# A change to a kernel

A Trainium2 kernel in Tile. Each change is traced through the code before it is run; then its result is given, and at the end why.

## The inputs

From the reference program:

~~~python
D_MODEL = 1024
BATCH = 1
SEQ = 256
DEPTH = 1
DEC_BATCH = 1
DEC_SEQ = 1024
PAST_LEN = 128
N_META = 16
GRID_W = 64
HEAD_DIM = 64
ATTN_WIDTH = D_MODEL // 2
N_Q_HEADS = ATTN_WIDTH // HEAD_DIM
N_KV_HEADS = N_Q_HEADS // 4
Q_PER_KV = N_Q_HEADS // N_KV_HEADS
KV_WIDTH = N_KV_HEADS * HEAD_DIM
FOURIER_WIDTH = D_MODEL // 2
N_FOURIER_GROUPS = 4
FOURIER_GROUP = FOURIER_WIDTH // N_FOURIER_GROUPS
D_FF = -(-(8 * D_MODEL) // (3 * 256)) * 256
IN_WIDTH = ATTN_WIDTH + 2 * KV_WIDTH + FOURIER_WIDTH + 2 * D_MODEL
ROPE_AXIS_DIM = HEAD_DIM // 2
ROPE_THETA = 10000.0
Q_BLOCK = 128
EPS = 1e-6
kernel_name = "hybrid_fnet_gqa_axial_rope_encoder"
_drawn_inputs = setup_inputs
def setup_inputs(seed: int = 0) -> dict:
    key = jax.random.key(seed)
    ks = jax.random.split(key, 14)
    def w(k, shape, fan_in, extra=1.0):
        return jax.random.normal(k, shape, jnp.float32) * (fan_in ** -0.5) * extra
    def gain(k, shape):
        return 1.0 + 0.02 * jax.random.normal(k, shape, jnp.float32)
    return {
        "x_prompt": jax.random.normal(ks[0], (BATCH, SEQ, D_MODEL), jnp.float32),
        "x_sample": jax.random.normal(ks[1], (DEC_BATCH, DEC_SEQ, D_MODEL), jnp.float32),
        "meta_tokens": jax.random.normal(ks[2], (N_META, D_MODEL), jnp.float32),
        "norm_mix_g": gain(ks[3], (DEPTH, D_MODEL)),
        "w_in": w(ks[4], (DEPTH, D_MODEL, IN_WIDTH), D_MODEL),
        "q_norm_g": gain(ks[5], (DEPTH, HEAD_DIM)),
        "k_norm_g": gain(ks[6], (DEPTH, HEAD_DIM)),
        "w_attn_o": w(ks[7], (DEPTH, ATTN_WIDTH, D_MODEL), ATTN_WIDTH),
        "w_four_o": w(ks[8], (DEPTH, FOURIER_WIDTH, D_MODEL), FOURIER_WIDTH),
        "w_out": w(ks[9], (DEPTH, D_MODEL, D_MODEL), D_MODEL),
        "norm_ffn_g": gain(ks[10], (DEPTH, D_MODEL)),
        "w_ffn_in": w(ks[11], (DEPTH, D_MODEL, 2 * D_FF), D_MODEL),
        "w_ffn_out": w(ks[12], (DEPTH, D_FF, D_MODEL), D_FF),
        "final_norm_g": gain(ks[13], (D_MODEL,)),
    }
def setup_inputs(seed=0):
    import zlib
    import numpy as np
    out = dict(_drawn_inputs(seed))
    spreads = {}
    factors = {'norm_mix_g': 6.827,
     'q_norm_g': 8.0,
     'k_norm_g': 8.0,
     'norm_ffn_g': 4.168,
     'final_norm_g': 2.739}
    for name, (base, spread) in spreads.items():
        noise = np.random.default_rng([zlib.crc32(name.encode()), seed]).standard_normal(out[name].shape)
        drawn = base * np.exp(spread * noise) if base else spread * noise
        out[name] = __import__('jax').numpy.asarray(drawn.astype(out[name].dtype))
    for name, factor in factors.items():
        out[name] = (out[name] * factor).astype(out[name].dtype)
    return out
~~~

## The kernel

This version passes the check below. Parts that the changes do not touch are left out, as marked.

~~~python
from collections import deque
import numpy as np
import concourse.bacc as bacc
import concourse.bass as bass
import concourse.tile as tile
from concourse import mybir
F32 = mybir.dt.float32
F32R = mybir.dt.float32r
AF = mybir.ActivationFunctionType
ALU = mybir.AluOpType
AX = mybir.AxisListType
PSUM = bass.MemoryType.PSUM
# ... lines 13 to 16 left out
N_META = 16
# ... lines 18 to 20 left out
NKV = 2
# ... lines 22 to 25 left out
SEQ_P = 256
LS = SEQ_S + N_META
LP = SEQ_P + N_META
SCALE = HD ** -0.5
CH_N = (512, 512, 256)
# ... lines 31 to 41 left out
QSTART = 22
KVSTART = 60
# ... lines 44 to 55 left out
class Slots:
# ... lines 57 to 64 left out
    def get(self, name, dtype=F32, where=""):
        best = []
        if self.free:
            best.append((self.free[0][0] + (1 << 30) * (where == "t"), 2, None))
        if where != "s":
            for i, (dt, _, parts) in self.open.items():
                if dt == dtype and parts:
                    best.append((parts[0][0], 0, i))
            if self.free3:
                best.append((self.free3[0][0] + (1 << 29), 1, None))
        _, kind, i = min(best, key=lambda b: b[:2])
        if kind == 2:
            i = self.free.popleft()[1]
            return Slot(("s", i), self.tile(f"slot{i}", 1, dtype, name))
        if kind == 1:
            when, i = self.free3.popleft()
            self.open[i] = dtype, self.tile(f"three{i}", 3, dtype, name), deque((when, j) for j in range(3))
        _, t, parts = self.open[i]
        j = parts.popleft()[1]
        return Slot(("p", i, j), t[:, j * SLOT : (j + 1) * SLOT])
# ... lines 85 to 87 left out
    def put(self, *slots):
        for s in slots:
            self.clock += 1
            kind, i = s.i[:2]
            if kind == "s":
                self.free.append((self.clock, i))
            elif kind == "t":
                self.free3.append((self.clock, i))
            else:
                parts = self.open[i][2]
                parts.append((self.clock, s.i[2]))
                if len(parts) == 3:
                    del self.open[i]
                    self.free3.append((self.clock, i))
# ... lines 102 to 108 left out
def f32(ap):
    return ap.bitcast(F32)
def run_all(gen):
    for _ in gen:
        pass
def weave(main, side, share):
    debt, live = 0.0, True
    for cost in main:
        debt += cost * share
        while live and debt > 0:
            try:
                debt -= next(side)
            except StopIteration:
                live = False
# ... lines 123 to 134 stand in the diff
        if self.live:
            run_all(self.gen)
def chain(*gens):
    for g in gens:
        yield from g
class Kernel:
    def __init__(self, tc, nc, a, o, pools):
        self.tc, self.nc, self.a, self.o = tc, nc, a, o
        self.const, self.small, self.dram, big = pools
        self.later = None
        self.sl = Slots(big, N_SLOTS, N_TRIPLES)
# ... lines 146 to 151 left out
        self.gates = [
            [self.dram.tile([P, n], F32, name=f"gate{u}_{i}") for i, n in enumerate(CH_N)]
# ... lines 154 to 158 left out
        self.a_d = [[self.dram.tile([512, n], F32, name=f"a_d{i}{x}") for x in range(2)] for i, n in enumerate(CH_N)]
        self.f_d = self.dram.tile([516, NL], F32, name="f_d")
        self.fo_d = [self.dram.tile([P, 1280], F32, name=f"fo_d{i}") for i in range(8)]
    def split(self, src, n, name, lo_engine=None, where=""):
        nc = self.nc
        hi, lo = self.sl.get(name + "h", F32R, where), self.sl.get(name + "l", F32R, where)
        nc.scalar.copy(hi[:, :n], src[:, :n])
        (lo_engine or nc.gpsimd).tensor_tensor(lo[:, :n], src[:, :n], f32(hi[:, :n]), op=ALU.subtract)
        return hi, lo
    def load_split(self, srcs, n, name, lo_engine=None, where=""):
        raw = self.sl.get(name, F32, where)
        self.nc.sync.dma_start(raw[:, :n], srcs)
        hi, lo = self.split(raw, n, name, lo_engine, where)
        self.sl.put(raw)
        return hi, lo
    def three(self, out, pairs, first=True, last=True):
        mm = self.nc.tensor.matmul
        n = len(pairs)
        for i, ((sh, slo), (mh, ml)) in enumerate(pairs):
            mm(out, sh, mh, start=first and i == 0, stop=False)
            mm(out, sh, ml, start=False, stop=False)
            mm(out, slo, mh, start=False, stop=last and i == n - 1)
    def rstd(self, ss, n, scale, eps, name):
# ... lines 182 to 184 left out
        nc.gpsimd.tensor_scalar(r[:p, 0, :n], ss, scale, eps, op0=ALU.mult, op1=ALU.add)
        nc.gpsimd.tensor_tensor(r[:p, 1, :n], r[:p, 0, :n], self.mhalf[:p, :n], op=ALU.pow)
        return r[:, 1, :]
    def norm(self, x, out, g, rows=P, name=""):
# ... lines 189 to 192 left out
        if g is None:
            nc.vector.tensor_scalar(out[:rows, :D], x[:rows, :D], r[:rows, 0:1], None, op0=ALU.mult)
            return
        nc.vector.scalar_tensor_tensor(
            out[:rows, :D], x[:rows, :D], r[:rows, 0:1], g[:rows, :D], op0=ALU.mult, op1=ALU.mult
# ... lines 198 to 212 left out
    def free_hT(self, t):
        self.sl.put(*t["hi"], *t["lo"])
# ... lines 215 to 219 left out
    def transpose_pair(self, hs, t, off, ps, name, tag="tr"):
# ... lines 221 to 231 left out
    def gained(self, t, ks, lo, hi, pt):
        n = hi - lo
        for part in range(2):
            for j, k in enumerate(ks):
# ... lines 236 to 239 left out
                else:
                    self.nc.vector.scalar_tensor_tensor(l, src, g, f32(h), op0=ALU.mult, op1=ALU.subtract)
    def stage_a(self, ps):
        nc, a, sl = self.nc, self.a, self.sl
        order = [(0, 0), (0, 256), (2, 0), (1, 0), (1, 256)]
        loaded = {}
        def load(i):
            if i >= len(order):
                return
            c, off = order[i]
            src = a["x_prompt"] if c == 2 else a["x_sample"]
            base = off if c == 2 else c * 512 + off
            xs = []
            for j in range(2):
                x = sl.get("x")
                nc.sync.dma_start(x[:, :D], src[base + j * P : base + (j + 1) * P, :])
                xs.append(x)
            loaded[i] = xs
        wf = []
        def load_w():
            if len(wf) < 4:
                wf.append(self.load_split(a["w_f"][len(wf)], D, "wf", nc.vector))
        E = mybir.EngineType
        self.hT = [None, None, None]
        self.fT = [sl.get(f"fT{g}") for g in range(4)]
        self.fTp = [sl.get(f"fTp{g}") for g in range(2)]
        def tiles(i):
            c, off = order[i]
            if self.hT[c] is None:
                self.hT[c] = self.new_hT(c, "hT", 272)
            hs = []
            for x in loaded.pop(i):
# ... lines 272 to 274 left out
                hs.append(h)
            run_all(self.transpose_pair(hs, self.hT[c], off, ps, f"x{i}"))
            sl.put(*hs)
        def meta():
            self.norm(xm, hm, None, N_META, "m")
            pt = ps.tile([P, 512], F32, tag="tr", name="mtr")
            for k in range(KD):
                nc.tensor.transpose(
                    pt[:, k * N_META : (k + 1) * N_META], hm[:N_META, k * P : (k + 1) * P], self.ident[:N_META, :N_META]
                )
            self.gained(self.hT[2], range(KD), 256, 272, pt)
            sl.put(xm, hm)
        def fgemm(c, lo, hi):
            n = hi - lo
            for g in range(4):
                wh, wl = wf[g]
                pf = ps.tile([P, 512], F32, tag="mm", name=f"f{c}_{g}")
                self.three(
                    pf[:, :n],
                    [
                        ((wh[:, k * P : (k + 1) * P], wl[:, k * P : (k + 1) * P]), self.hpair(self.hT[c], k, lo, hi))
# ... lines 296 to 298 left out
                if c < 2:
                    b = N_META + 512 * c + lo
                    nc.scalar.copy(self.fT[g][:, b : b + n], pf[:, :n])
                else:
                    b = (g % 2) * 272
                    fp = self.fTp[g // 2]
                    nc.scalar.copy(fp[:, b + N_META : b + 272], pf[:, :256])
                    nc.vector.tensor_copy(fp[:, b : b + N_META], pf[:, 256:272])
                    nc.vector.tensor_copy(self.fT[g][:, :N_META], pf[:, 256:272])
        load(0)
# ... lines 309 to 314 left out
        with self.tc.manual_schedule(engines={E.PE, E.Activation, E.DVE, E.Pool}):
            x0, x1 = loaded.pop(0)
# ... lines 317 to 319 left out
            nc.vector.scalar_tensor_tensor(
                h1[:, :D], x1[:, :D], 1.0, x1[:, :D], op0=ALU.mult, op1=ALU.mult, accum_out=ss[:, 1:2]
            )
            pg = ps.tile([P, 512], F32, tag="mm", name="gain")
            nc.tensor.transpose(pg[:, :KD], rows[:KD, :P], self.ident[:KD, :KD])
            nc.vector.tensor_copy(self.gcol[:], pg[:, :KD])
            for x, h, i in ((x0, h0, 0), (x1, h1, 1)):
                r = self.rstd(ss[:, i : i + 1], 1, 1.0 / D, EPS, f"x0{i}")
                nc.vector.tensor_scalar(h[:, :D], x[:, :D], r[:, 0:1], None, op0=ALU.mult)
            wf.append(self.split(raw, D, "wf"))
            sl.put(raw, x0, x1, rows)
            self.hT[0] = self.new_hT(0, "hT")
            run_all(self.transpose_pair([h0, h1], self.hT[0], 0, ps, "x0"))
            sl.put(h0, h1)
        load_w()
        load(1)
# ... lines 336 to 338 left out
        load(2)
        xm, hm = sl.get("xm"), sl.get("hm")
        nc.sync.dma_start(xm[:N_META, :D], a["meta_tokens"])
        fgemm(0, 0, 256)
        tiles(2)
        meta()
        load(3)
        fgemm(0, 256, 512)
        tiles(3)
        load(4)
        fgemm(2, 0, 272)
        tiles(4)
        fgemm(1, 0, 512)
# ... lines 352 to 360 stand in the diff
                raws[i] = sl.get("wg")
                nc.sync.dma_start(raws[i][:, :D], a["w_g"][order[i]])
        def need(i, half):
            if i >= len(order):
                return
            if half == 0:
                units[i] = sl.get("wgh", F32R), sl.get("wgl", F32R)
            hi, lo = units[i]
            s = slice(half * 512, (half + 1) * 512)
            nc.scalar.copy(hi[:, s], raws[i][:, s])
            lo_engine.tensor_tensor(lo[:, s], raws[i][:, s], f32(hi[:, s]), op=ALU.subtract)
            if half:
# ... lines 373 to 379 stand in the diff
                work()
            else:
                self.later.append(work)
        load(0)
        need(0, 0)
        need(0, 1)
        load(1)
# ... lines 387 to 394 stand in the diff
                for k in range(KD):
                    s = slice(k * P, (k + 1) * P)
                    self.three(
                        pg[:, :n], [((wh[:, s], wl[:, s]), self.hpair(self.hT[c], k, 0, n))], k == 0, k == KD - 1
                    )
                    if c == chunks[0] and k == 1:
                        do(lambda i=i: need(i + 1, 0))
                    if c == chunks[0] and k == 4:
                        do(lambda i=i: (need(i + 1, 1), load(i + 2)))
                    if k == KD - 1:
                        do(lambda u=u, c=c, n=n, pg=pg: out(u, c, n, pg))
                    yield 3 * n / 2.4
            sl.put(wh, wl)
    def fourier(self, ps):
        nc, a, sl = self.nc, self.a, self.sl
        E = [sl.get(f"fe{j}") for j in range(2)]
        O = [sl.get(f"fo{j}") for j in range(2)]
        Ep, Op = sl.get("fep"), sl.get("fop")
        def fold(src, b, L, e, eb, o, ob, eng):
            h = L // 2
            eng.tensor_tensor(
                e[:, eb + 1 : eb + h], src[:, b + 1 : b + h], src[:, b + L - 1 : b + h : -1], op=ALU.add
            )
            eng.tensor_tensor(
                o[:, ob + 1 : ob + h], src[:, b + 1 : b + h], src[:, b + L - 1 : b + h : -1], op=ALU.subtract
# ... lines 420 to 423 left out
        for g in range(4):
            b = (g % 2) * 521
            fold(self.fT[g], 0, LS, E[g // 2], b, O[g // 2], b, nc.vector)
            fold(self.fTp[g // 2], (g % 2) * 272, LP, Ep, g * 137, Op, g * 137, nc.vector)
# ... lines 428 to 431 left out
        def chan(seq):
# ... lines 433 to 436 left out
            for j in range(nt):
# ... lines 438 to 452 left out
                for base, w, src in ((0, 64, ev[:, :, :64]), (256, 1, ev[:, :, 64:65])):
                    hv = u.v(4, w, b + base)[:m]
                    lv = u.v(4, w, b + 260 + base)[:m]
                    nc.scalar.copy(hv, src)
                    nc.vector.tensor_tensor(lv, src, f32(hv), op=ALU.subtract)
                b = (j % 2) * 512
                u = uo[j // 2]
                nc.scalar.copy(u[:m, b : b + 256], po[:m, :256])
                nc.vector.tensor_tensor(u[:m, b + 256 : b + 512], po[:m, :256], f32(u[:m, b : b + 256]), op=ALU.subtract)
# ... lines 462 to 479 left out
        def u_of(kind, p, uu, j, m):
            if kind == "e":
                return u_e(uu, j, m, p, 0), u_e(uu, j, m, p, 1)
            if kind == "o":
                return u_o(uu, j, m, p, 0), u_o(uu, j, m, p, 1)
            return u_4(uu, j, m, 0), u_4(uu, j, m, 1)
        def store(kind, p, st, lo, n):
            row = {"e": p * P, "o": 256 + p * P, "4": 512}[kind]
            m = 4 if kind == "4" else P
            nc.sync.dma_start(self.f_d[row : row + m, lo : lo + n], st[:m, :n])
        ms = [P, 9]
        for kind, p in kinds:
            rows = 4 if kind == "4" else P
            pf = ps.tile([P, 512], F32, tag="mm", name=f"fp{kind}{p}")
            tb = 2 * NLP if kind == "o" else 0
            self.three(
                pf[:rows, :NLP],
                [
                    (u_of(kind, p, up, j, m), (tp[j][:m, tb : tb + NLP], tp[j][:m, tb + NLP : tb + 2 * NLP]))
# ... lines 499 to 501 left out
            st = self.small.tile([P, 512], F32, tag="stage", name=f"fps{kind}{p}")
            nc.vector.tensor_copy(st[:rows, :NLP], pf[:rows, :NLP])
            store(kind, p, st, NLS, NLP)
# ... lines 505 to 513 left out
        for i, (kind, p) in enumerate(kinds):
            if i == 1:
                tab("s")
            rows = 4 if kind == "4" else P
            tt = tabs["s" if kind == "o" else "c"]
            st = sl.get("fst")
            for half in range(2):
                pf = ps.tile([P, 512], F32, tag="mm", name=f"fs{kind}{p}{half}")
                b = half * 260
                self.three(
                    pf[:rows, :260],
                    [
                        (u_of(kind, p, us, j, m), (tt[j][:m, b : b + 260], tt[j][:m, 520 + b : 520 + b + 260]))
# ... lines 527 to 548 left out
        nc, sl = self.nc, self.sl
# ... lines 550 to 581 left out
    def kv_pass(self, ps):
        nc, a, sl = self.nc, self.a, self.sl
# ... lines 584 to 636 left out
    def q_pass(self, ps):
        nc, a, sl = self.nc, self.a, self.sl
# ... lines 639 to 642 left out
        for c, off, rows, t in self.TILES[:10]:
# ... lines 644 to 654 left out
            def post(t=t, qs=qs):
                qT = sl.get("qT")
                for half in range(2):
                    pt = ps.tile([P, 512], F32, tag="tr", name=f"qtr{t}{half}")
                    for i in range(4):
                        b = (half * 4 + i) * P
                        nc.tensor.transpose(pt[:, i * P : (i + 1) * P], f32(qs[:, b : b + P]), self.ident[:])
                    (nc.scalar.copy if half else nc.vector.tensor_copy)(qT[:, half * 512 : (half + 1) * 512], pt[:])
# ... lines 663 to 672 left out
    def attention(self, ps, tiles, tag_s, tag_v):
        nc, sl = self.nc, self.sl
        units = [(t, g) for t in tiles for g in range(NKV)]
# ... lines 676 to 682 left out
        class Second:
            def __init__(me, t, g, ps4, slots):
# ... lines 685 to 687 left out
                me.keys.append((self.V[10], N_META, n * P))
# ... lines 689 to 691 left out
            def turn(me):
# ... lines 693 to 697 left out
                nc.scalar.copy(pT[:rows, :512], pt[:rows, :])
                nc.vector.tensor_tensor(pT[:rows, 512:1024], pt[:rows, :], f32(pT[:rows, :512]), op=ALU.subtract)
                if len(late) == 2:
                    product()
                late.append((me, me.j, pT))
# ... lines 703 to 706 left out
        def product():
# ... lines 708 to 719 left out
            nc.scalar.copy(aos[:, :512], me.pv[:])
# ... lines 721 to 729 left out
        def turns(k):
            for me, ready in list(queue):
# ... lines 732 to 738 left out
        for i, (t, g) in enumerate(units):
            if g == 0:
                load_q(tiles.index(t) + 1)
            if t < 8:
                seq, L, cuts = "s", LS, (0, 264, 776, LS)
            else:
                seq, L, cuts = "p", LP, (0, LP)
            per = SLOT // L
            ps4, slots = [], []
            for h in range(4):
                hq = q[t][:, (4 * g + h) * P : (4 * g + h + 1) * P]
                if S is None or t < 8:
                    S = ps.tile([P, 1536], F32, tag=tag_s, name=f"S{t}{g}{h}")
                base = 248 if t < 8 else (4 * i + h) % 3 * 512
                for lo, hi in zip(cuts, cuts[1:]):
# ... lines 754 to 759 left out
                nc.vector.tensor_reduce(nb, S[:, base : base + L], axis=AX.X, op=ALU.max, negate=True)
# ... lines 761 to 763 left out
                if h % per == 0:
                    slots.append(sl.get("p"))
                p = slots[-1][:, (h % per) * L : (h % per + 1) * L]
                self.last_exp = nc.scalar.activation(p, S[:, base : base + L], AF.Exp, bias=nb, accum_out=total)
                yield "end" if i + 1 == len(units) else seq, 0, False
                def scale(p=p, rc=rc, total=total):
                    nc.vector.reciprocal(rc, total)
                    nc.vector.tensor_scalar(p, p, rc, None, op0=ALU.mult)
                ps4.append(p)
                turns(1)
                yield "end" if i + 1 == len(units) else seq, 0 if queue else 1000, True
                n += 1
            if g == NKV - 1:
                sl.put(q.pop(t))
                if t == tiles[-1]:
                    sl.put(*self.kv_slots[:6])
            queue.append((Second(t, g, ps4, slots), n + 1))
        scale()
        while queue:
            for half in range(2):
                turns(half)
                yield "drain", 0, True
            n += 1
        while late:
            product()
# ... lines 789 to 795 stand in the diff
            else:
                self.later.append(work)
        def load(i):
            if i < 8:
# ... lines 800 to 805 stand in the diff
            w = raws.pop(i)
            vec = nc.vector.tensor_tensor
            vec(w[:, :256], w[:, :256], w[:, 512:768], op=ALU.add)
            vec(w[:, 256:512], w[:, 768:1024], w[:, 256:512], op=ALU.subtract)
            u = units[i] = sl.get("wmf2", F32R)
            nc.scalar.copy(u[:, :512], w[:, :512])
            vec(u[:, 512:1024], w[:, :512], f32(u[:, :512]), op=ALU.subtract)
            sl.put(w)
        raw = [sl.get("fr") for _ in range(4)]
        for k, r in enumerate(raw):
            nc.sync.dma_start(r[:, :NL], self.f_d[k * P : (k + 1) * P, :])
        tails = [(sl.get("x64r"), sl.get("x64", F32R), self.f_d[512:516, :], NL, 32)]
        tails.append((sl.get("y64r"), sl.get("y64", F32R), a["w_64"], D, 64))
# ... lines 819 to 822 left out
        load(0)
        yield 0
        fh, fl = [], []
        def part(r):
            h, l = sl.get("fh", F32R), sl.get("fl", F32R)
            nc.scalar.copy(h[:, :NL], r[:, :NL])
            nc.gpsimd.tensor_tensor(l[:, :NL], r[:, :NL], f32(h[:, :NL]), op=ALU.subtract)
            sl.put(r)
            fh.append(h)
            fl.append(l)
        def tail(r, t, n, lo):
            for b in (0, 32, 64):
                nc.scalar.copy(t[b : b + 4, :n], r[b : b + 4, :n])
            x = slice(lo, lo + 4)
# ... lines 837 to 842 stand in the diff
        x64, y64 = tails[0][1], tails[1][1]
        for r in raw:
            do(lambda r=r: part(r))
        yield 1500
        for i in range(8):
            for half in range(2):
                c = slice(half * HL, (half + 1) * HL)
                pp = []
                for odd in range(2):
                    pm = self.mm[0].tile([P, 512], F32, tag=self.mm[1], name=f"fo{i}{half}{odd}")
                    if odd == 0:
                        nc.tensor.matmul(
                            pm[:, :HL], y64[:68, i * P : (i + 1) * P], x64[:68, c], start=True, stop=False
                        )
                    for k in range(2 * odd, 2 * odd + 2):
                        u = units[i]
                        w = u[:, k * P : (k + 1) * P], u[:, 512 + k * P : 512 + (k + 1) * P]
                        self.three(
                            pm[:, :HL], [(w, (fh[k][:, c], fl[k][:, c]))], odd == 1 and k == 2, k % 2 == 1
                        )
# ... lines 863 to 869 stand in the diff
                    nc.scalar.copy(st[:, 512 : 512 + HL], pp[1][:, :HL])
                    spans = [(1, HL, LS, 0, 0)]
                    if half:
                        spans = [(1 + HL, NLS - HL, LS, 0, 0), (1, NLP, LP, NLS - HL, SEQ_S)]
# ... lines 874 to 890 stand in the diff
        nc, sl = self.nc, self.sl
        n = CH_N[c]
        per = 1024 // n
        out = self.af[c] = []
        pieces = [(self.a_d[c], j) for j in range(4 // per)]
        loaded = {}
        def load(i):
            if i == len(pieces):
                return
            srcs, j = pieces[i]
            loaded[i] = [sl.get("af") for _ in srcs]
            for src, raw in zip(srcs, loaded[i]):
                nc.sync.dma_start(
                    raw.v(per, n), src[:][j * per * P : (j + 1) * per * P, :].rearrange("(k p) n -> p k n", p=P)
                )
        load(0)
        yield 1
        for i in range(len(pieces)):
            load(i + 1)
            raws = loaded.pop(i)
            if len(raws) == 2:
                r, x = (r[:, :1024] for r in raws)
                nc.vector.tensor_tensor(r, r, x, op=ALU.add)
            out.append(self.split(raws[0], 1024, "af", nc.vector, "t"))
            sl.put(*raws)
            yield 1
# ... lines 917 to 983 stand in the diff
                if i % per == 0:
                    where = "s" if c else "t"
                    mh.append(sl.get(f"mh{c}", F32R, where))
                    ml.append(sl.get(f"ml{c}", F32R, where))
                pm = self.mm[0].tile([P, 512], F32, tag=self.mm[1], name=f"m{c}{i}")
                for k in range(4):
                    w = hl[:, k * P : (k + 1) * P], hl[:, 512 + k * P : 512 + (k + 1) * P]
                    mv = tuple(af[c][k // per][x][:, (k % per) * n : (k % per + 1) * n] for x in range(2))
# ... lines 992 to 1003 stand in the diff
    def w_out(self, tiles, ps, then=None, apart=False):
        nc, a, sl = self.nc, self.a, self.sl
        units = {}
        def need(i):
            if i < 8 and i not in units:
                engine = nc.vector if i in DVELO else nc.gpsimd
                units[i] = self.load_split(a["w_out"][i], 1024, "wo", engine, "s")
        def left(t, k):
            c = t // 4
            n = CH_N[c]
# ... lines 1014 to 1023 left out
        def add(t, half, acc):
            X = self.X[t][:, half * 512 : (half + 1) * 512]
            nc.vector.tensor_tensor(X, X, acc[:], op=ALU.add)
            if half:
                nc.sync.dma_start(self.x_d[t][:], self.X[t][:, :D])
        need(0)
        yield 0
        for half in range(2):
            acc = [
                ps[0].tile([P, 512], F32, tag="out" if i < 4 else "in", name=f"wo{t}{half}")
                for i, t in enumerate(tiles)
            ]
            if half and apart:
                need(7)
                next(then)
                for ti, t in enumerate(tiles):
                    for kk in range(4):
                        product(acc[ti], t, kk, units[4 + kk])
                        yield 1300
                    add(t, half, acc[ti])
                for kk in range(4):
                    sl.put(*units.pop(4 + kk))
                continue
            for kk in range(4):
                i = half * 4 + kk
                need(i + 1)
                if apart and kk >= 2:
                    need(i + 3)
# ... lines 1052 to 1057 left out
                if i == 7:
                    next(then)
                w = units.pop(i)
# ... lines 1061 to 1064 left out
            for ti, t in enumerate(tiles):
                add(t, half, acc[ti])
# ... lines 1067 to 1079 left out
    def h2_norm(self, tiles, gf):
        for t in tiles:
            if t not in self.h2:
                h = self.h2[t] = self.sl.get("h2", F32, "s")
                self.norm(self.X[t], h, gf, P, f"n2{t}")
                self.sl.put(self.X.pop(t))
    def second_norm(self, u, v, chunk, off, gf, ps):
        nc, sl = self.nc, self.sl
        self.h2_norm((u, v), gf)
        hs = [self.h2.pop(t) for t in (u, v)]
        yield LAG
        def turn(i, half):
            pt = ps.tile([P, 512], F32, tag="in", name=f"h2{u}{i}{half}")
            for k in range(4):
                kk = 4 * half + k
                nc.tensor.transpose(pt[:, k * P : (k + 1) * P], hs[i][:, kk * P : (kk + 1) * P], self.ident[:])
            return pt[:]
        def put(op, src):
            if (chunk, op) not in self.left:
                self.left_op(chunk, op)
            h, l, n, bh, bl = self.left[chunk, op]
            hv, lv = (x.v(4, n, b)[:, :, off : off + P] for x, b in ((h, bh), (l, bl)))
            sv = src.rearrange("p (k c) -> p k c", k=4)
            nc.scalar.copy(hv, sv)
            nc.vector.tensor_tensor(lv, sv, f32(hv), op=ALU.subtract)
# ... lines 1105 to 1112 left out
        nc.scalar.copy(a21, p21)
        s1 = add(hs[1][:, :512], a21, p22, ALU.subtract)
        put(1, s1)
        yield 2000
        s2 = add(hs[0][:, :512], s1, p11, ALU.subtract)
        put(3, s2)
        yield 1000
        put(4, add(a21, p11, a21, ALU.subtract))
# ... lines 1121 to 1127 left out
    def ffn_units(self):
        nc, a, sl = self.nc, self.a, self.sl
        raws = {}
        def load(e, x):
            if e < len(STEPS):
                raw = raws[e, x] = sl.get("wi", F32, "s")
                nc.sync.dma_start(raw[:, :1024], a["w_fi"][2 * STEPS[e][0] + x])
        def add(out, x, y):
            nc.vector.tensor_tensor(out, x, y, op=ALU.add)
        load(0, 0)
# ... lines 1138 to 1163 left out
    def ffn_in(self, ps, units, side, then):
        nc, sl = self.nc, self.sl
        s0, s1, s2 = (sl.get(f"sc{i}", F32, "s") for i in range(3))
        scratch = [(s1[:, 0:384], s1[:, 384:768], s0[:, 0:768], s2[:, 0:768])]
        ahead = deque()
        def need(n):
            while len(ahead) < n:
                w = next(units, None)
                if w is None:
                    return
                ahead.append(w)
        vec = nc.vector.tensor_tensor
        p5, gate = {}, {}
        for e, (f, chunks) in enumerate(STEPS):
# ... lines 1178 to 1239 left out
    def ffn_out(self, ps):
        nc, a, sl = self.nc, self.a, self.sl
# ... lines 1242 to 1244 left out
        order = [(j, k) for j in range(7) for k in ks]
        raws, left, right, w, loaded, late = {}, {}, {}, {}, set(), deque()
        def load(i):
            if i >= len(order) or i in loaded:
                return
            loaded.add(i)
            j, k = order[i]
            raws[i] = sl.get("act")
            nc.sync.dma_start(raws[i][:, :640], self.act_d[j][k][:])
            if j < 2:
                w[k, j] = sl.get("wfo")
                nc.sync.dma_start(w[k, j][:, :D], a["w_fo"][k + j * NH])
        def add(out, x, y):
            vec(out, x, y, op=ALU.add)
        def need(i):
            if i >= len(order) or i in left:
                return
            j, k = order[i]
            b11, b12 = w[k, 0][:, :512], w[k, 0][:, 512:1024]
            if j > 1:
                b21, b22 = w[k, 1][:, :512], w[k, 1][:, 512:1024]
            if j == 1:
                add(b11, b11, b12)
            if j == 3:
                add(b11, b11, b22)
            if j == 4:
                add(b12, b12, b22)
            src = (b11, b11, b21 if j > 1 else None, b11, b12, b22 if j > 1 else None, b21 if j > 1 else None)[j]
            raw = raws.pop(i)
            left[i] = [sl.get("act2", F32R) for _ in range(2)]
            for x, (lo, n) in zip(left[i], ((0, 384), (384, 256))):
                nc.scalar.copy(x[:, :n], raw[:, lo : lo + n])
                vec(x[:, n : 2 * n], raw[:, lo : lo + n], f32(x[:, :n]), op=ALU.subtract)
            sl.put(raw)
            r = right[i] = sl.get("wfo2", F32R)
            nc.scalar.copy(r[:, :512], src)
            vec(r[:, 512:1024], src, f32(r[:, :512]), op=ALU.subtract)
            if j == 4:
                add(b21, b21, b11)
                sl.put(w[k, 0])
            if j == 6:
                sl.put(w[k, 1])
# ... lines 1287 to 1294 left out
        def product(acc, i, t, lo=0, hi=512):
            r = right[i]
            self.three(
                acc[:, : hi - lo],
                [(cols(i, t), (r[:, lo:hi], r[:, 512 + lo : 512 + hi]))],
                order[i][1] == ks[0],
                order[i][1] == ks[-1],
            )
        X = {}
        def load_x(half):
            for t in halves[half]:
# ... lines 1306 to 1311 left out
        for i in range(3):
            load(i)
        for i in range(2):
            need(i)
        yield
        u2, t5 = parts(), parts()
        for j in range(7):
            acc = {}
            for kk in range(NH):
                i = j * NH + kk
                lead = LEAD[j]
                for x in range(lead + 2):
                    load(i + x)
                for x in range(lead + 1):
                    need(i + x)
# ... lines 1327 to 1336 left out
                if j < 6:
                    sl.put(*left.pop(i), right.pop(i))
# ... lines 1339 to 1356 left out
    def ffn_sum(self, j, t, acc, X, halves, u2, t5, gl, late):
        vec = self.nc.vector.tensor_tensor
        x1, x2 = (X.get(h[t]) for h in halves)
        if j == 0:
            self.nc.scalar.copy(u2[t], acc[:])
        elif j == 1:
            self.nc.scalar.copy(t5[t], acc[:])
# ... lines 1364 to 1367 left out
        elif j == 3:
            vec(u2[t], u2[t], acc[:], op=ALU.add)
            vec(t5[t], t5[t], u2[t], op=ALU.subtract)
        elif j == 4:
            v = x2[:, 512:1024]
            vec(v, v, acc[:], op=ALU.subtract)
            vec(v, v, t5[t], op=ALU.add)
            vec(u2[t], u2[t], acc[:], op=ALU.add)
        elif j == 5:
# ... lines 1377 to 1379 left out
            late.append((halves[0][t], x1))
# ... lines 1381 to 1388 left out
    def finish_part(self, t, X, y, p, gl):
# ... lines 1390 to 1395 left out
        def gain(lo, hi):
            nc.vector.tensor_tensor(X[:, lo:hi], X[:, lo:hi], gl[:, lo:hi], op=ALU.mult)
        if i:
            gain(*THIRDS[i - 1])
        if i == 2:
# ... lines 1401 to 1403 left out
            nc.vector.tensor_scalar(y[:, :512], X[:, :512], r[:, 0:1], None, op0=ALU.mult)
# ... lines 1405 to 1408 left out
        y = self.sl.get("y")
        self.norm(X, y, gl, P, f"fin{t}")
        self.store(t, y, 0, D, self.nc.sync)
        self.sl.put(y, X)
    def psum(self, name, tags):
        return PsumPools(self.tc, name, tags)
    def build(self):
        sl = self.sl
        with self.psum("pa", {"tr": 3, "mm": 4}) as ps:
# ... lines 1418 to 1437 stand in the diff
        units = self.ffn_units()
        w1 = self.w_out((4, 6, 5, 7), ps_e, units, True)
        w02 = self.w_out((0, 2, 1, 3, 8, 9), ps_e, w1)
        m12 = self.merge([1, 2], w02)
        m0 = self.merge([0], m12)
        with self.psum("pd", {"S": (1, 1536), "tr": 2, "pv": 1, "g": 2}) as ps:
            E = mybir.EngineType
            self.mm = ps, "g"
            with self.tc.manual_schedule(engines={E.PE, E.Activation, E.DVE}):
                later = self.later = deque()
# ... lines 1448 to 1454 stand in the diff
            af = self.load_af(0)
            next(af)
            gates(1300)
            next(m0)
# ... lines 1459 to 1466 stand in the diff
            run_all(m0)
            run_all(m12)
            gf = self.load_gain("norm_ffn_g")
            run_all(w02)
            self.left, self.h2 = {}, {}
            pairs = [self.second_norm(u, v, i >= 3, i % 3 * P, gf, ps) for i, (u, v) in enumerate(PAIRS)]
            early = chain(*pairs[:3])
            with self.tc.manual_schedule(engines={E.PE}):
                weave(w1, early, 1.0)
                run_all(early)
# ... lines 1477 to 1479 left out
            self.ffn_in(ps, units, chain(*pairs[3:]), out)
            run_all(out)
# ... lines 1482 to 1499 left out
def tables():
# ... lines 1501 to 1505 left out
    def pos(L, nt, ls):
        n = np.arange(nt * P)[:, None]
        ang = 2 * np.pi * ((n * ls[None]) % L) / L
        keep = (n <= L // 2) * (L ** -0.5)
        return np.cos(ang) * keep, np.sin(ang) * keep
    for s, x in zip("cs", pos(LS, 5, np.arange(1, 521))):
        t["pos_" + s] = np.concatenate(parts(x), axis=1).reshape(5, P, 1040)
    cp, sp = pos(LP, 2, np.arange(1, NLP + 1))
# ... lines 1514 to 1522 left out
    t["rope_m"] = rope(np.full(N_META, -1), np.arange(N_META))
    return {k: np.ascontiguousarray(v, dtype=np.float32) for k, v in t.items()}
def layout(x_prompt, x_sample, meta_tokens, norm_mix_g, w_in, q_norm_g, k_norm_g, w_attn_o, w_four_o, w_out,
# ... lines 1526 to 1528 left out
    def units(m):
# ... lines 1530 to 1546 left out
    ug, uu = units(wfi[:, :D_FF]), units(wfi[:, D_FF:])
    d = {
# ... lines 1549 to 1555 left out
        "w_f": units(w[:, 768:1280]),
        "w_g": units(w[:, 1280:]),
        "w_q": rows(w[:, :512], 2),
        "w_kv": rows(w[:, 512:768], 4),
        "w_ma": units(A(w_attn_o)[0]),
        "w_mf": units(fa),
        "w_64": w4[:, 64],
        "w_mb": units(fb),
# ... lines 1564 to 1568 left out
def kernel(**inputs):
# ... lines 1570 to 1573 left out
    a = {k: nc.dram_tensor(k, v.shape, F32, kind="ExternalInput").ap() for k, v in arrays.items()}
    o = {
        "y_prompt": nc.dram_tensor("y_prompt", (SEQ_P, D), F32, kind="ExternalOutput").ap(),
        "y_sample": nc.dram_tensor("y_sample", (SEQ_S, D), F32, kind="ExternalOutput").ap(),
    }
    with tile.TileContext(nc) as tc:
        with (
            tc.tile_pool(name="const", bufs=1) as const,
            tc.tile_pool(name="small", bufs=2) as small,
            tc.tile_pool(name="dram", bufs=1, space=DRAM) as dram,
            tc.tile_pool(name="big", bufs=1) as big,
# ... lines 1585 to 1589 left out
~~~

## The check

Each version is built for the chip and then run in the instruction-level simulator with its race detector on. The run must end, and the outputs must be finite and agree with the reference within bounds. A version can fail by a data race, a semaphore race, a deadlock, NaN or inf, wrong values, a read of memory that it has not written, or a refusal by the build. The simulator fills memory that was never written with NaN and refuses most reads of bytes that still belong to an earlier tile. Tile gives a tile its slot at its first write; tiles of one tag take their slots in the order in which the code first writes them, while other ready work may be reordered; a deadlock over slots is found when the kernel is built.

## Change 1, to the kernel above

~~~diff
--- before.py
+++ after.py
@@ -123,12 +123,19 @@
     return live
 class Filler:
     def __init__(self, gen):
-        self.gen, self.debt, self.live = gen, 0.0, True
-    def __call__(self, cost):
+        self.gen, self.debt, self.live, self.held = gen, 0.0, True, False
+    def __call__(self, cost, later=None):
         self.debt += cost
+        if self.held and later:
+            return
+        self.held = False
         while self.live and self.debt > 0:
             try:
-                self.debt -= next(self.gen)
+                cost = next(self.gen)
+                if cost is None:
+                    self.held = True
+                    return
+                self.debt -= cost
             except StopIteration:
                 self.live = False
     def rest(self):
@@ -352,9 +359,8 @@
         for h, l in wf:
             sl.put(h, l)
     FILL = {"s": 640, "p": 400, "end": 640, "drain": 900}
-    def gate_gen(self, chunks, lo_engine, then=None):
+    def gate_gen(self, order, chunks, lo_engine):
         nc, a, sl = self.nc, self.a, self.sl
-        order = list(range(16))
         raws, units = {}, {}
         def load(i):
             if i < len(order):
@@ -373,7 +379,10 @@
                 sl.put(raws.pop(i))
         def out(u, c, n, pg):
             st = self.small.tile([P, 512], F32, tag="stage", name=f"gs{u}_{c}")
-            nc.scalar.copy(st[:, :n], pg[:, :n])
+            if u < 8:
+                nc.scalar.copy(st[:, :n], pg[:, :n])
+            else:
+                nc.scalar.activation(st[:, :n], pg[:, :n], AF.Sigmoid)
             nc.scalar.dma_start(self.gates[u][c][:], st[:, :n])
         def do(work):
             if self.later is None:
@@ -387,8 +396,6 @@
         yield 0
         for i, u in enumerate(order):
             wh, wl = units.pop(i)
-            if then and i == 14:
-                next(then)
             for c in chunks:
                 n = CH_N[c]
                 pg = self.mm[0].tile([P, 512], F32, tag=self.mm[1], name=f"g{u}_{c}")
@@ -789,7 +796,9 @@
         sl.put(*self.kv_slots[6:])
     def fourier_out(self):
         nc, a, sl = self.nc, self.a, self.sl
-        raws, units = {}, {}
+        self.free_hT(self.hT[1])
+        self.free_hT(self.hT[2])
+        raws, units, gates = {}, {}, {}
         def do(work):
             if self.later is None:
                 work()
@@ -800,6 +809,12 @@
                 raws[i] = sl.get("wmf")
                 nc.sync.dma_start(raws[i][:, :512], a["w_mf"][i])
                 nc.sync.dma_start(raws[i][:, 512:1024], a["w_mb"][i])
+        def load_gates(i):
+            if i < 8:
+                gates[i] = sl.get("fg"), sl.get("fgp")
+                for c in range(3):
+                    b, n = 512 * (c % 2), CH_N[c]
+                    nc.sync.dma_start(gates[i][c // 2][:, b : b + n], self.gates[8 + i][c][:])
         def need(i):
             if i >= 8:
                 return
@@ -837,6 +852,7 @@
             nc.gpsimd.tensor_tensor(t[x, :n], r[x, :n], f32(t[x, :n]), op=ALU.subtract)
             sl.put(r)
         load(1)
+        load_gates(0)
         do(lambda: need(0))
         for r, t, _, n, lo in tails:
             do(lambda r=r, t=t, n=n, lo=lo: tail(r, t, n, lo))
@@ -863,7 +879,7 @@
                         yield 3 * HL / 2.2
                     pp.append(pm)
                 if half == 0:
-                    do(lambda i=i: (need(i + 1), load(i + 2)))
+                    do(lambda i=i: (need(i + 1), load(i + 2), load_gates(i + 1)))
                 def out(i=i, half=half, pp=pp):
                     st, sd = sl.get("fst"), sl.get("fsd")
                     nc.scalar.copy(st[:, :HL], pp[0][:, :HL])
@@ -874,17 +890,25 @@
                     for l, n, L, b, t0 in spans:
                         skip = max(0, N_META - l)
                         x, y = st[:, b : b + n], st[:, 512 + b : 512 + b + n]
-                        nc.gpsimd.tensor_tensor(sd[:, b + skip : b + n], x[:, skip:], y[:, skip:], op=ALU.add)
-                        t = t0 + l + skip - N_META
-                        nc.sync.dma_start(self.fo_d[i][:, t : t + n - skip], sd[:, b + skip : b + n])
+                        d = sd[:, b + skip : b + n]
+                        nc.gpsimd.tensor_tensor(d, x[:, skip:], y[:, skip:], op=ALU.add)
+                        g = gates[i][L == LP]
+                        t = l + skip - N_META
+                        nc.gpsimd.tensor_tensor(d, d, g[:, t : t + n - skip], op=ALU.mult)
+                        t += t0
+                        nc.sync.dma_start(self.fo_d[i][:, t : t + n - skip], d)
                         n -= l + n - 1 == L // 2
                         d = sd[:, 512 + b : 512 + b + n]
                         nc.gpsimd.tensor_tensor(d, x[:, n - 1 :: -1], y[:, n - 1 :: -1], op=ALU.subtract)
-                        t = t0 + L - (l + n - 1) - N_META
+                        t = L - (l + n - 1) - N_META
+                        nc.gpsimd.tensor_tensor(d, d, g[:, t : t + n], op=ALU.mult)
+                        t += t0
                         nc.sync.dma_start(self.fo_d[i][:, t : t + n], d)
                     sl.put(st, sd)
+                    if half:
+                        sl.put(*gates.pop(i))
                 do(out)
-                yield 0
+                yield None
             do(lambda i=i: sl.put(units.pop(i)))
         do(lambda: sl.put(*fh, *fl, x64, y64))
     def load_af(self, c):
@@ -917,67 +941,57 @@
     def merge(self, chunks, then):
         nc, a, sl = self.nc, self.a, self.sl
         raws, units = {}, {}
+        first = 0 in chunks
         def load(i):
             if i == 8:
                 return
-            wa = sl.get("wm")
-            nc.sync.dma_start(wa[:, :512], a["w_ma"][i])
+            wa = None
+            if first:
+                wa = sl.get("wm")
+                nc.sync.dma_start(wa[:, :512], a["w_ma"][i])
             gts = []
             for c in chunks:
                 n = CH_N[c]
-                gt, fo = sl.get("gt"), sl.get("fo")
+                gt = sl.get("gt")
                 nc.sync.dma_start(gt[:, :n], self.gates[i][c][:])
-                nc.sync.dma_start(gt[:, n : 2 * n], self.gates[8 + i][c][:])
-                gts.append((gt, fo))
+                nc.sync.dma_start(gt[:, n : 2 * n], self.fo_d[i][:, 512 * c : 512 * c + n])
+                gts.append(gt)
             raws[i] = wa, gts
-        def load_fo(i):
-            if i == 8:
-                return
-            for c, (gt, fo) in zip(chunks, units[i][1] if i in units else raws[i][1]):
-                n = CH_N[c]
-                nc.sync.dma_start(fo[:, :n], self.fo_d[i][:, 512 * c : 512 * c + n])
-        def gate_fo(i):
-            if i == 8:
-                return
-            for c, (gt, fo) in zip(chunks, units[i][1]):
-                n = CH_N[c]
-                nc.gpsimd.tensor_tensor(fo[:, :n], fo[:, :n], gt[:, n : 2 * n], op=ALU.mult)
         def need(i):
             if i == 8:
                 return
-            wa, gts = raws.pop(i)
-            hl = sl.get("wm2", F32R, "t")
-            nc.scalar.copy(hl[:, :512], wa[:, :512])
-            nc.vector.tensor_tensor(hl[:, 512:1024], wa[:, :512], f32(hl[:, :512]), op=ALU.subtract)
-            for c, (gt, fo) in zip(chunks, gts):
+            wa, units[i] = raws.pop(i)
+            if first:
+                hl = sl.get("wm2", F32R, "t")
+                nc.scalar.copy(hl[:, :512], wa[:, :512])
+                nc.vector.tensor_tensor(hl[:, 512:1024], wa[:, :512], f32(hl[:, :512]), op=ALU.subtract)
+                sl.put(wa)
+                self.wm.append(hl)
+            for c, gt in zip(chunks, units[i]):
                 n = CH_N[c]
                 with self.tc.issue_after(self.last_exp.ins):
-                    nc.scalar.activation(gt[:, : 2 * n], gt[:, : 2 * n], AF.Sigmoid)
-            sl.put(wa)
-            units[i] = hl, gts
+                    nc.scalar.activation(gt[:, :n], gt[:, :n], AF.Sigmoid)
+        if first:
+            self.wm = []
         load(0)
         need(0)
         af = self.af
-        if 0 not in chunks:
+        if not first:
             for c in chunks:
-                run_all(self.load_af(c))
+                if c not in af:
+                    run_all(self.load_af(c))
         for c in chunks:
             self.M[c] = [], []
         load(1)
         yield 0
-        load_fo(0)
-        load_fo(1)
-        gate_fo(0)
         for i in range(8):
             need(i + 1)
-            gate_fo(i + 1)
             if i < 6:
                 load(i + 2)
-                load_fo(i + 2)
-            hl, gts = units.pop(i)
+            hl, gts = self.wm[i], units.pop(i)
             if i == 7:
                 next(then)
-            for c, (gt, fo) in zip(chunks, gts):
+            for c, gt in zip(chunks, gts):
                 n = CH_N[c]
                 mh, ml = self.M[c]
                 per = 1024 // n
@@ -992,12 +1006,13 @@
                     self.three(pm[:, :n], [(w, mv)], k == 0, k == 3)
                     yield 3 * n / 2.4
                 nc.vector.tensor_tensor(gt[:, :n], pm[:, :n], gt[:, :n], op=ALU.mult)
-                nc.vector.tensor_tensor(gt[:, :n], gt[:, :n], fo[:, :n], op=ALU.add)
+                nc.vector.tensor_tensor(gt[:, :n], gt[:, :n], gt[:, n : 2 * n], op=ALU.add)
                 b = (i % per) * n
                 nc.scalar.copy(mh[-1][:, b : b + n], gt[:, :n])
                 nc.vector.tensor_tensor(ml[-1][:, b : b + n], gt[:, :n], f32(mh[-1][:, b : b + n]), op=ALU.subtract)
-                sl.put(gt, fo)
-            sl.put(hl)
+                sl.put(gt)
+            if not first:
+                sl.put(hl)
         for c in chunks:
             for h, l in af[c]:
                 sl.put(h, l)
@@ -1418,20 +1433,20 @@
             self.stage_a(ps)
         with self.psum("pb", {"mm": 4, "tr": 2, "g": 2}) as ps:
             self.mm = ps, "g"
-            gates = self.gate_gen([0], self.nc.vector)
+            four = self.gate_gen(range(8, 16), [0, 1, 2], self.nc.vector)
+            gates = chain(self.gate_gen(range(8), [0], self.nc.vector), four)
             q_pass, kv_pass = self.q_pass(ps), self.kv_pass(ps)
             def ahead(main, start, then):
                 for i, cost in enumerate(main):
                     if i == start:
                         next(then)
                     yield cost
-            weave(ahead(self.fourier(ps), QSTART, q_pass), gates, 0.6)
-            weave(ahead(q_pass, KVSTART, kv_pass), gates, 0.62)
-            weave(kv_pass, gates, 0.6)
+            weave(ahead(self.fourier(ps), QSTART, q_pass), gates, 1.1)
+            weave(ahead(q_pass, KVSTART, kv_pass), gates, 1.1)
+            weave(kv_pass, gates, 1.1)
             run_all(gates)
             self.free_hT(self.hT[0])
-            fo = self.fourier_out()
-            gates = Filler(chain(self.gate_gen([1, 2], self.nc.gpsimd, fo), fo))
+            gates = Filler(chain(self.gate_gen(range(8), [1, 2], self.nc.gpsimd), self.fourier_out()))
             next(gates.gen)
         self.M, self.X, self.af = {}, {}, {}
         ps_e = []
@@ -1448,7 +1463,7 @@
                 for kind, more, slack in self.attention(ps, [8, 9] + list(range(8)), "S", "pv"):
                     while slack and later:
                         later.popleft()()
-                    gates(self.FILL[kind] + more)
+                    gates(self.FILL[kind] + more, later)
                 while later:
                     later.popleft()()
                 self.later = None
@@ -1459,8 +1474,6 @@
             for _ in af:
                 gates(1300)
             gates.rest()
-            self.free_hT(self.hT[1])
-            self.free_hT(self.hT[2])
         with self.psum("pe", {"in": 4, "out": 4}) as ps:
             self.mm = ps, "in"
             ps_e.append(ps)
~~~

### Trace

1. Inventory, in diff order.
- `Filler` gains `held`, a `later` argument and handling of a `None` cost.
- `gate_gen` takes `order` and loses `then`; its `out` applies Sigmoid for `u >= 8`.
- `fourier_out` frees `hT[1]` and `hT[2]` first, loads gate rows into slots `fg`/`fgp`, multiplies on gpsimd before each `fo_d` store, and yields `None` per half.
- `merge` keeps eight `wm2` tiles in `self.wm`, drops the `fo` slot, and loads gated `fo_d` into `gt[:, n:2n]`.
- `build` reorders the gate units, uses shares of 1.1, passes `later`, and drops the late `free_hT` calls.

2. `None` costs. Could a `None` reach `debt -= next(side)` in `weave`? The woven `gates` chain holds only `gate_gen`, whose yields are `0` and `3 * n / 2.4`. `fourier_out` is only in the `Filler`, which tests `if cost is None`. `rest` uses `run_all`, which ignores values. Both generators that could matter are covered.

3. Deferred work. With `self.later` set, `do` appends. After `yield None`, a call with nonempty `later` returns. The slack turn first runs `while slack and later`, so `later` is empty and `held` clears. Unit i half 0 queues `need(i + 1)`, `load(i + 2)`, `load_gates(i + 1)`, then `out`. All have run before half 1 continues, so `units[i + 1]` and `gates[i + 1]` exist before unit i+1. After attention `later` is drained, `self.later = None`, and `gates(1300)` passes no `later`, so nothing stays held for ever.

4. Start of `fourier_out`. Are `fh`, `x64` and `units[0]` filled before the first product? The `do` calls precede `yield 1500`. Debt on entry is at most about 640 in the late tiles, leaving about -860. Two further calls of 640 are needed to make it positive, and each head yields one slack False and one slack True. The slack turn drains before it calls `gates`, so the parts run first.

5. Early free. `self.free_hT(self.hT[1])` executes when the chained `gate_gen(range(8), [1, 2])` has ended, so all its matmuls on `hT[1]` and `hT[2]` are already traced. `gate_gen` over units 8 to 15 finished under `run_all(gates)`. The deferred gate work reads `pg` and `raws`, not `hT`. `hT[0]` is still freed after `run_all(gates)`, and its chunk 0 is covered for units 0-7 and 8-15. No reader is left behind.

6. Gate coverage. Units 0-7 chunk 0, units 8-15 chunks 0-2, units 0-7 chunks 1-2: every `self.gates[u][c]` is stored once. `load_gates` reads `self.gates[8 + i][c]`, whose stores were traced in the earlier PSUM block, and Tile orders them. Destination columns: c=0 at 0-511 and c=1 at 512-1023 of `fg`, c=2 at 0-255 of `fgp`.

7. Gate indices, with NLS=520, NLP=136 and HL=328, which agree with 656 columns in two halves.
- Half 0: l=1, skip=15, so t=0, width 313; mirror t=1040-328-16=696, width 328, ending at 1023.
- Half 1 sample: l=329, n=192, t=313 to 504; n becomes 191, mirror t=1040-519-16=505 to 695.
- Prompt: t=0 to 120; n becomes 135, mirror t=272-135-16=121 to 255, using `g = gates[i][1]`.
Every token is gated exactly once; `t += t0` then gives the same `fo_d` column as before. Both operands lie in SBUF, so gpsimd is legal, and the in-place multiply names the same element.

8. Moved read. Merge's `load` now reads `self.fo_d[i]` before its `yield 0`: `load(0)` and `load(1)` run at `next(m0)`, ahead of `gates.rest()`. The old `load_fo` came after. Are units 0 and 1 stored by then? That decides whether unwritten DRAM is read.
Gate work in the filler: per unit 8×640 + 8×320 = 7680, times 8 = 61440. Attention's budget: 4 prompt units × 8 yields × 400 = 12800; about 4000 extra from unit 0's empty queue, later empty queues not counted; 16 sample units × 8 × 640 = 81920, without the drain. Total at least 98720. At least some 37000 remains after the gate units. A Fourier half costs 4×3×328/2.2, about 1790, so two units need about 7200 plus 1500.

9. The hold could slow that. A half takes about three calls, at most about four when rounded to a slack turn. `fourier_out` begins by sample call 72 of 128 at the latest, leaving at least 56 calls: at least 14 halves at the slow rate. Units 0 and 1 are four halves. `while later: later.popleft()()` then runs any waiting `out`, before `next(m0)`. Hence the `fo_d[0]` and `fo_d[1]` stores precede those loads in program order. `load(2)` onward runs in later resumptions of `m0`, after `gates.rest()`.

10. Merge arithmetic. Sigmoid now covers only `gt[:, :n]`; the second half holds already gated Fourier output and is added. Applying Sigmoid in `gate_gen` replaces the one dropped here, so nothing is squashed twice. The Trainium skill's ScalarE page counts sigmoid among the table functions and lets ScalarE read PSUM, so the new activation is legal.

11. Shared weights. `m0` resets `self.wm` on its first resumption and appends in `need(0)` to `need(7)`. `m12` is started by `next(then)` at i=7, after `need(7)` ran at i=6. So `self.wm[i]` exists for all eight. `m12` puts each `hl` after both chunks used it; `m0` does not, since `if not first`.

12. Slots. The exact pool total cannot be formed, as the counts are not shown. At `m12`'s start the old set was one live `wm2` of `m0`, one of `m12`, two `wa` at most and eight `gt`/`fo`: about 12. The new one is eight `wm2` plus four `gt`: 12. Mid-`m0` holds up to about four more than before, but below that later peak. In attention, freeing `hT[1]` and `hT[2]` returns far more than the four `fg`/`fgp` take. `fg`/`fgp` are put only after the last multiplies, at `if half: sl.put(*gates.pop(i))`.

13. Weighing. The riskiest new access is `m0`'s early `fo_d` load; the fill budget together with the drain of `later` closes it. Slot pressure around the retained `wm2` tiles is the remaining uncertainty, with no fault shown by the printed lines. The forecast is a pass.

Verdict before the run: it passes the check (chance of passing: 85 in 100).

### Result

The version passed the check.

## Why change 1 passed

A near version deadlocked:

~~~text
DeadlockException: Deadlock detected!
Tile wmf_772_5599 (needed by I-5600, InstDMACopy from kernel.py::803) is waiting for a slot of tag 'slot18' of pool 'big' (bufs=1); all of that tag's slots are held by wmf_743_5434.
Tile fo010_5580 (needed by I-5581, InstMatmult from kernel.py::863) is waiting for a slot of tag 'g' of pool 'pd' (bufs=2); all of that tag's slots are held by fo000_5511, fo001_5541.
If the tiles on a line above must be live at the same time, raise bufs= for their tag or give some of them another tag.
  line 1585, in kernel: with tile.TileContext(nc) as tc:
~~~

From that version to this one:

~~~diff
--- before.py
+++ after.py
@@ -124,10 +124,17 @@
 class Filler:
     def __init__(self, gen):
-        self.gen, self.debt, self.live = gen, 0.0, True
-    def __call__(self, cost):
+        self.gen, self.debt, self.live, self.held = gen, 0.0, True, False
+    def __call__(self, cost, later=None):
         self.debt += cost
+        if self.held and later:
+            return
+        self.held = False
         while self.live and self.debt > 0:
             try:
-                self.debt -= next(self.gen)
+                cost = next(self.gen)
+                if cost is None:
+                    self.held = True
+                    return
+                self.debt -= cost
             except StopIteration:
                 self.live = False
@@ -902,5 +909,5 @@
                         sl.put(*gates.pop(i))
                 do(out)
-                yield 0
+                yield None
             do(lambda i=i: sl.put(units.pop(i)))
         do(lambda: sl.put(*fh, *fl, x64, y64))
@@ -1457,5 +1464,5 @@
                     while slack and later:
                         later.popleft()()
-                    gates(self.FILL[kind] + more)
+                    gates(self.FILL[kind] + more, later)
                 while later:
                     later.popleft()()
~~~

The fragile place is the PSUM tag `g`, which the near version's message gives as `bufs=2`. One half of a `fourier_out` unit takes both slots, one `pm` for each `odd`. They come free only through `out`, which `do(out)` puts on `later` during attention.

With `yield 0`, leftover debt let the same `Filler` call go on into the next half. I-5581 needs `fo010_5580`, while `fo000_5511` and `fo001_5541` hold both slots and their `out` is not yet issued.

PE, Activation and DVE are under `manual_schedule`, so the code's order binds. Likely, attention's ACT or DVE work traced in between needs PE work behind that matmul, so `need(1)` and `out` never run. That fits the other line: `wmf_772_5599` waits for `slot18`, held by `wmf_743_5434`, which only `need` puts back.

`yield None` sets `self.held`, and `if self.held and later: return` stops the next half until `while slack and later` has drained the queue. The old `out` is then traced before a third `pm`. The rule comes from the code and the message: a PSUM slot's release must not stand behind work that itself needs the in-order engine to pass the matmul that waits for it. The build found the cycle, so the near version gave no program.

On a chip. No chip run of this version is shown, and a pass in the simulator leaves that open.

The trace in hindsight. The forecast was right, but only partly for the real cause. Step 3 decided it: "All have run before half 1 continues". It used this for `units` and `gates`; no step counts the two `g` slots, and step 13 called the early `fo_d` read riskiest.

Step 12 is false: "eight `gt`/`fo`: about 12". At `m12`'s start `m0` still holds its own pair, so the old set is two `wm2`, one `wa` and ten `gt`/`fo`, 13. The new "eight `wm2` plus four `gt`: 12" also omits `m0`'s `gt`: 13. The conclusion, no growth, stands.

Step 12 on the space returned by freeing `hT` rested on sizes left out. The pass settles slot pressure and the early `fo_d` read in the simulator.

To carry over. When a filler interleaves matmuls with evacuations put on a deferred list, count the PSUM slots of the tag per step, and, where the next step's matmul needs a slot that is still held, check that the list is drained before that matmul is traced.
